# A change to a kernel

A Trainium2 kernel in raw Bass. Each change is traced through the code before it is run; then its result is given, and at the end why.

## The inputs

From the reference program:

~~~python
D_MODEL = 1024
BATCH = 1
SEQ = 2048
DEPTH = 1
DEC_BATCH = 1
DEC_SEQ = 64
PAST_LEN = 1024
CHUNK = 64
N_BRANCH = 4
W_BR = D_MODEL // 2
GMLP_CHUNK = 128
GMLP_HEADS = 4
GMLP_HD = W_BR // GMLP_HEADS
CONV_K = 31
POOL_WINDOWS = (2, 4, 8, 16)
POOL_GROUPS = len(POOL_WINDOWS)
POOL_GD = W_BR // POOL_GROUPS
POOL_STATE = max(POOL_WINDOWS) - 1
SHORT_K = 3
N_PARTS = 12
N_IN = N_PARTS * W_BR + N_BRANCH * D_MODEL
SPLITS = tuple(W_BR * i for i in range(1, N_PARTS + 1))
EPS = 1e-6
kernel_name = 'hybrid_gated_branch_streaming_step'
_drawn_inputs = setup_inputs
def setup_inputs(seed: int = 0) -> dict:
    key = jax.random.key(seed)
    ks = jax.random.split(key, 22)
    n = jax.random.normal
    f32 = jnp.float32
    return {
        'x_prompt': n(ks[0], (BATCH, SEQ, D_MODEL), f32),
        'x_sample': n(ks[1], (DEC_BATCH, DEC_SEQ, D_MODEL), f32),
        'state_conformer_conv': 0.5 * n(ks[2], (DEPTH, DEC_BATCH, CONV_K - 1, W_BR), f32),
        'state_pool': n(ks[3], (DEPTH, DEC_BATCH, POOL_STATE, W_BR), f32),
        'state_short_conv': 0.5 * n(ks[4], (DEPTH, DEC_BATCH, SHORT_K - 1, W_BR), f32),
        'g_pre': 1.0 + 0.05 * n(ks[5], (DEPTH, D_MODEL), f32),
        'g_post': 1.0 + 0.05 * n(ks[6], (DEPTH, D_MODEL), f32),
        'w_in': n(ks[7], (DEPTH, D_MODEL, N_IN), f32) * D_MODEL ** -0.5,
        'b_gate': 0.02 * n(ks[8], (DEPTH, N_BRANCH * D_MODEL), f32),
        'ln_v_g': 1.0 + 0.05 * n(ks[9], (DEPTH, W_BR), f32),
        'ln_v_b': 0.02 * n(ks[10], (DEPTH, W_BR), f32),
        'w_s': n(ks[11], (DEPTH, GMLP_HEADS, GMLP_CHUNK, GMLP_CHUNK), f32) * GMLP_CHUNK ** -0.5,
        'b_s': 1.0 + 0.1 * n(ks[12], (DEPTH, GMLP_HEADS, GMLP_CHUNK), f32),
        'conv_b_w': n(ks[13], (DEPTH, CONV_K, W_BR), f32) * CONV_K ** -0.5,
        'conv_b_bias': 0.02 * n(ks[14], (DEPTH, W_BR), f32),
        'ln_b_g': 1.0 + 0.05 * n(ks[15], (DEPTH, W_BR), f32),
        'ln_b_b': 0.02 * n(ks[16], (DEPTH, W_BR), f32),
        'pool_w': n(ks[17], (DEPTH, POOL_GROUPS, POOL_GD, POOL_GD), f32) * POOL_GD ** -0.5,
        'pool_scale': 1.0 + 0.1 * n(ks[18], (DEPTH, W_BR), f32),
        'conv_d_w': n(ks[19], (DEPTH, SHORT_K, W_BR), f32) * SHORT_K ** -0.5,
        'w_branch': n(ks[20], (DEPTH, N_BRANCH, W_BR, D_MODEL), f32) * W_BR ** -0.5,
        'w_out': n(ks[21], (DEPTH, D_MODEL, D_MODEL), f32) * D_MODEL ** -0.5,
    }
def setup_inputs(seed=0):
    import zlib
    import numpy as np
    out = dict(_drawn_inputs(seed))
    spreads = {}
    factors = {'state_short_conv': 8.768,
     'b_gate': 8.0,
     'ln_v_b': 2.725,
     'conv_b_bias': 6.788,
     'ln_b_g': 3.954,
     'ln_b_b': 23.286,
     'state_pool': 3.302,
     'pool_scale': 3.015,
     'b_s': 3.374}
    for name, (base, spread) in spreads.items():
        noise = np.random.default_rng([zlib.crc32(name.encode()), seed]).standard_normal(out[name].shape)
        drawn = base * np.exp(spread * noise) if base else spread * noise
        out[name] = __import__('jax').numpy.asarray(drawn.astype(out[name].dtype))
    for name, factor in factors.items():
        out[name] = (out[name] * factor).astype(out[name].dtype)
    return out
~~~

## The kernel

This version passes the check below. Parts that the changes do not touch are left out, as marked.

~~~python
import concourse.bass as bass
from concourse import mybir
F32 = mybir.dt.float32
F32R = mybir.dt.float32r
ALU = mybir.AluOpType
ACT = mybir.ActivationFunctionType
P = 128
DM = 1024
WB = 512
SEQ = 2048
DEC = 64
KT = DM // P
CT = WB // P
# ... lines 14 to 16 left out
SH = 2
EPS = 1e-6
BLK = 512
TPB = BLK // P
NBLK = SEQ // BLK
WMAX = BLK + DEC
RING = 4
# ... lines 24 to 35 left out
SEVEN = [("M", 4), ("G0", 4), ("D", 8), ("G1", 4), ("G2", 4), ("Z", 2), ("G3", 4)]
PAIRS = [(n, q) for n, c in SEVEN for q in range(c)]
# ... lines 38 to 48 left out
CHUNKS = 8
TOK = 2
N1 = WMAX - TOK * P
SEVEN0 = 2
NH = 2 * NPAIR
NH_ALL = NH + 2 * NB
HW = WB // 2
# ... lines 56 to 107 left out
def is_seven(j):
    return j >= SEVEN0
# ... lines 110 to 118 left out
def chunk_stream():
# ... lines 120 to 123 left out
    for j in range(SEVEN0, NBLK):
# ... lines 125 to 140 left out
        for p, (name, q) in enumerate(PAIRS):
            pair_at[j, p] = len(stream), counted
            g = PAIR_TILE[p]
            srcs = [("main", g, 0), ("sum", p, 1), ("sum", p, 2), ("sum", p, 0), ("main", g, 1), ("sum", p, 3),
# ... lines 145 to 147 left out
            for src in srcs:
                counted += 1
                put(src, ("chunk", counted))
# ... lines 151 to 157 left out
STREAM, STREAM_DONE, PAIR_AT, UNIT_AT = chunk_stream()
NS = len(STREAM)
TURN = (NS - 1) % CHUNKS // 2 + 1
def build(nc, x_t, x_rows, w_main, w_half, w_branch, cols, rows, bs_rows, ws_t, mask_t, pool_w, ident_in,
          st_conv, st_pool, st_short, y_t, y_rows, conv_p, pool_p, short_p, conv_s, pool_s,
          short_s, v_s):
    at = [0]
    def sb(name, shape, dt=F32, addr=None):
        n = 4
        for s in shape[1:]:
            n *= s
        if addr is None:
            addr = at[0]
# ... lines 171 to 181 stand in the diff
    out1_at = [out_at + CT * WMAX * 4, out_at + 3 * CT * WMAX * 4]
    raw_at = at[0]
    w_raw = [sb(f"w_raw{s}", [P, DM]) for s in range(RING)]
    g_tok = sb("g_tok", [P, DM], addr=raw_at)
    y_g = sb("y_g", [P, TOK, DM], addr=raw_at + DM * 4)
    pair_at = at[0]
    w_pair = [sb(f"w_pair{s}", [P, 2, DM], F32R) for s in range(RING)]
    w_near = sb("w_near", [P, RING, 2, DM], F32R, addr=pair_at)
    w_hi, w_lo = [w[:, 0, :] for w in w_pair], [w[:, 1, :] for w in w_pair]
    chunk = [sb(f"chunk{c}", [P, 2, WB], F32R, addr=pair_at + c * 2 * WB * 4) for c in range(CHUNKS)]
    s_parts = nc.dram_tensor("s_parts", (NPAIR + NB, 2, P, 4, 2, HW), F32).ap()
    split_main = nc.dram_tensor("split_main", (MAIN, P, 2, DM), F32).ap()
# ... lines 194 to 197 left out
    mg_lo, mg_hi = (sb(n, [P, CT, WMAX], F32R, addr=at[0] - o) for n, o in
# ... lines 199 to 201 left out
    a = at[0]
    merged = sb("merged", [P, KT, WMAX])
    yT = sb("yT", [P, KT, WMAX], addr=a)
    y_nat = sb("y_nat", [P, TPB, DM], addr=a)
    g_half = [sb("g_half0", [P, WB], addr=a + TPB * DM * 4)]
    v_n = sb("v_n", [P, BLK // P + 1, WB], addr=a)
# ... lines 208 to 239 left out
    h_row = sb("h_row", [P, WMAX], addr=a)
    sq_y = sb("sq_y", [P, WMAX], addr=a + EL * 4)
    sum_lo = sb("sum_lo", [P, WMAX], F32R, addr=a + EL * 4)
    g_half.append(sb("g_half1", [P, WB], addr=at[0]))
    tmp = sb("tmp", [P, WMAX])
    diag_at = at[0]
    diag_hi = sb("diag_hi", [P, BLK // P + 1, P], F32R)
    sum_hi = sb("sum_hi", [P, WMAX], F32R, addr=at[0] - (BLK // P + 1) * P * 4)
# ... lines 248 to 252 left out
    bs_at = at[0]
# ... lines 254 to 256 left out
    poolw = sb("poolw", [P, CT, P], addr=at[0])
# ... lines 258 to 261 left out
    smp_g, smp_c, smp_d = (sb(f"smp_{n}", [P, CT, w]) for n, w in (("g", CH), ("c", PH), ("d", SH)))
    stats = sb("stats", [P, 8, 6])
    mv = sb("mv", [P, 8, 2])
    msq = sb("msq", [P, 8])
    rstd = sb("rstd", [P, 8])
# ... lines 267 to 273 stand in the diff
        if j == NBLK - 1:
            t_at = [raw_at + n * part for n in range(3)] + [xr_at + n * part for n in (1, 2, 3)] + [diag_at, xr_at]
            t4_late = sb("t4_late", [P, CT, hw], F32R, addr=bs_at)
            assert part <= 2 * (BLK // P + 1) * P * 4
# ... lines 278 to 285 stand in the diff
    side = nc.alloc_psum_tensor("side", [P, 2, 1024], F32).ap()
    sem = nc.alloc_semaphore
    w_landed = [sem(f"w_landed{s}") for s in range(RING)]
    w_hi_done, w_lo_done = sem("w_hi_done"), sem("w_lo_done")
    first_loaded = sem("first_loaded")
    ones_set, xg_hi_done, xg_ready = sem("ones_set"), sem("xg_hi_done"), sem("xg_ready")
    pre_ready, raw_sig_ready = sem("pre_ready"), sem("raw_sig_ready")
    split_stored = [sem(f"split_stored{s}") for s in range(RING)]
    const_loaded, const_ready, halo_zeroed = sem("const_loaded"), sem("const_ready"), sem("halo_zeroed")
    acc_done = sem("acc_done")
    acc_free = [sem(f"acc_free{s}") for s in range(2)]
    side_done, side_free = sem("side_done"), sem("side_free")
    z_sig_ready, sig_used = sem("z_sig_ready"), sem("sig_used")
    cpy_used, ext_used = sem("cpy_used"), sem("ext_used")
    vn_ready, pooled_ready, sums_ready = sem("vn_ready"), sem("pooled_ready"), sem("sums_ready")
    res_ready, merge_ready = sem("res_ready"), sem("merge_ready")
    xs_ready, h_hi_done, h_ready = sem("xs_ready"), sem("h_hi_done"), sem("h_ready")
    h_odd_ready = sem("h_odd_ready")
    sq_ready, sumsq_ready, diag_ready = sem("sq_ready"), sem("sumsq_ready"), sem("diag_ready")
    msq_ready, rstd_ready = sem("msq_ready"), sem("rstd_ready")
    ln_ready, lnsig_ready = sem("ln_ready"), sem("lnsig_ready")
    x_loaded = [sem(f"x_loaded{b}") for b in range(KT // 2)]
    o_done, o_taken = sem("o_done"), sem("o_taken")
    xn_loaded, dec_loaded = [sem(f"xn_loaded{h}") for h in range(2)], sem("dec_loaded")
    xres_loaded, y_ready, y_stored = sem("xres_loaded"), sem("y_ready"), sem("y_stored")
    lnv_loaded = sem("lnv_loaded")
    ln_used = sem("ln_used")
    far_landed = [sem(f"far_landed{s}") for s in range(RING)]
    tok_ready, tok_stored = sem("tok_ready"), sem("tok_stored")
    s_loaded = [sem(f"s_loaded{b}") for b in range(5)]
    s_summed, s_hi_done = sem("s_summed"), sem("s_hi_done")
# ... lines 317 to 323 stand in the diff
        return WMAX if j == NBLK - 1 else BLK
    def tiles(j):
        return [(0, WMAX // 2), (WMAX // 2, WMAX // 2)] if j == NBLK - 1 else [(0, BLK)]
    def n_tok(j):
        return BLK // P + (1 if j == NBLK - 1 else 0)
    def rows_of(t):
        return DEC if t == BLK // P else P
    def accv(s, j):
        if j == NBLK - 1:
            return acc[:, s, :, 0:WMAX // 2]
        return acc[:, s, 0, :]
# ... lines 335 to 341 left out
    def pieces(j, hist):
        out = []
        for t0, n, c0 in segments(j, hist):
            for b, (a0, m) in enumerate(tiles(j)):
                lo, hi = max(t0, a0), min(t0 + n, a0 + m)
                if lo < hi:
                    out.append((lo, hi - lo, c0 + lo - t0, b, lo - a0))
# ... lines 349 to 362 left out
    def half(j):
        return width(j) // 2
    def quarters(j):
        hw = half(j)
        return [zc[c][:, t * hw:(t + 1) * hw] for c in range(2) for t in range(2)]
    def banks(j, p):
        hw = half(j)
        if p >= 0 and PAIRS[p][0] == "D" and PAIRS[p][1] % 2:
            return [side[:, n // 2, n % 2 * 512:n % 2 * 512 + hw] for n in range(4)]
        return [acc[:, n // 2, n % 2, 0:hw] for n in range(4)]
# ... lines 373 to 375 left out
        return side[:, m % 2, :].rearrange("p (a n) -> p a n", a=2)[:, :, 0:WMAX // 2]
    def gp(j, p):
        return p if j == SEVEN0 else NPAIR + NB + p
    def chunk_no(j, p):
        return PAIR_AT[j, p][1]
# ... lines 381 to 386 stand in the diff
        if p < 0:
            return sum(sigs_of(*pair) for pair in PAIRS) + NB + p
        n = sum(sigs_of(*pair) for pair in PAIRS[:p])
        return n if j == SEVEN0 else n + NB + sum(sigs_of(*pair) for pair in PAIRS)
# ... lines 391 to 403 left out
    def rows_view(a, t0, n):
        return a[t0 * P:(t0 + n) * P, :].rearrange("(t p) c -> p t c", p=P)
    def out_bank(j, n):
        if n < CT:
            return acc[:, n // 2, n % 2, :]
        k = SIDE["P", j + 1] if j < NBLK - 1 else 0
        return side[:, (k + n // 2) % 2, n % 2 * 512:n % 2 * 512 + 512]
    def x_home(j):
        return xr if j == 0 else h_x
# ... lines 413 to 425 left out
    def _(sp):
# ... lines 427 to 430 left out
        def split_store(u, dst, n):
            sp.wait_ge(w_lo_done, u + 1)
            sp.dma_start(dst, f(w_pair[u % RING])[:, :, 0:n]).then_inc(split_stored[u % RING], 16)
        def s_load(h):
# ... lines 435 to 439 left out
            if h == NH:
                sp.wait_ge(xs_ready, KT * (SEVEN0 + 1))
# ... lines 442 to 467 left out
        for u, (name, r) in enumerate(units):
# ... lines 469 to 482 left out
            if u == RING - 1:
                for dst, src in [(bs_bc[:, :, :], bs_rows.partition_broadcast(P)),
                                 (ws[:, :, :], ws_t), (tmp[:, 0:P], mask_t), (poolw[:, :, :], pool_w),
                                 (smp_g[:, :, :], st_conv), (smp_c[:, :, :], st_pool), (smp_d[:, :, :], st_short)]:
                    sp.dma_start(dst, src).then_inc(const_loaded, 16)
# ... lines 488 to 497 left out
        def load_chunk(n):
            if n < CHUNKS:
                sp.wait_ge(acc_done, SEVEN0 * UPB + SEVEN_AT - RING + n // 2 + 1)
            else:
                of, count = STREAM_DONE[n - CHUNKS]
                sp.wait_ge(acc_done if of == "unit" else chunk_done, count)
            sp.dma_start(f(chunk[n % CHUNKS]), chunk_source(*STREAM[n])).then_inc(chunk_landed[n % CHUNKS], 16)
# ... lines 505 to 526 left out
        for m in (0, 1, 4, 2, 5, 3, 6, 7):
            if m < RING:
                slot = (m + TURN) % RING
                sp.wait_ge(chunk_done, last_chunk(slot))
                sp.dma_start(f(w_near)[:, slot, :, :], split_rows(MAIN0["O"] + m)).then_inc(w_landed[slot], 16)
            else:
                sp.wait_ge(chunk_done, chunk_no(NBLK - 1, NPAIR - 1) + 6)
                sp.dma_start(f(w_far)[:, m - RING, :, :], split_rows(MAIN0["O"] + m)).then_inc(far_landed[m - RING], 16)
# ... lines 535 to 540 left out
    def _(pool):
        def lo(u, n):
            pool.wait_ge(w_hi_done, u + 1)
            s = u % RING
            pool.tensor_tensor(w_lo[s][:, 0:n], w_raw[s][:, 0:n], f(w_hi[s])[:, 0:n],
                               ALU.subtract).then_inc(w_lo_done, 1)
        def tick(u):
            if u + AHEAD < UPB:
                lo(u + AHEAD, unit_tiles(u + AHEAD) * P)
# ... lines 550 to 588 left out
        def h_part(j, k):
            pool.wait_ge(h_hi_done, j * KT + k + 1)
            if is_seven(j):
                pool.wait_ge(t_summed, 4 * (j - SEVEN0) + (2 if k < CT else 4))
            w = width(j)
# ... lines 594 to 604 stand in the diff
                    power(TPB)
                if (name, r) in (("G2", 9), ("G3", 3)):
                    power(TPB + 1)
                if name == "O":
                    h_part(1, r)
                sum_steps(u)
        for j in range(1, NBLK):
            last = j == NBLK - 1
            if is_seven(j):
                if j == SEVEN0:
                    pool.wait_ge(acc_done, SEVEN0 * UPB)
# ... lines 616 to 618 left out
                if j == SEVEN0:
# ... lines 620 to 644 left out
    def _(act):
# ... lines 646 to 649 left out
        def tick(j, u, r, like):
            if j or isinstance(u, int) and u + AHEAD >= UPB:
                return
            s = (r + AHEAD) % RING
            n = unit_tiles(like + AHEAD) * P
            if not isinstance(u, int) or u >= 1:
                act.wait_ge(acc_done, u)
            stored = (u - r) * (16 // RING) + (r + AHEAD) // RING * 16
            if not isinstance(u, int) or stored:
                act.wait_ge(split_stored[s], stored)
            act.wait_ge(w_landed[s], (u - r) * (16 // RING) + ((r + AHEAD) // RING + 1) * 16)
            act.activation(w_hi[s][:, 0:n], w_raw[s][:, 0:n], ACT.Copy).then_inc(w_hi_done, 1)
# ... lines 662 to 669 left out
        def t_cast(j, t):
            act.wait_ge(t_summed, 4 * (j - SEVEN0) + (1, 3, 2, 4).index(t) + 1)
            act.activation(t_hi[j, t][:, :, :], t_sum[j, t][:, :, :], ACT.Copy).then_inc(t_hi_done, 1)
        def copy_p1(j, p):
            if p == 0:
                act.wait_ge(sig_used, 64 * j + 8)
            if -NB < p < 0 or p > 0 and PAIRS[p - 1][0] in "MDZ":
                act.wait_ge(pair_used, 2 * gp(j, p))
            elif p or j > SEVEN0:
                act.wait_ge(pair_sig, sigs_before(j, p))
            act.wait_ge(chunk_done, chunk_no(j, p) + 1)
            act.activation(quarters(j)[3], banks(j, p)[0], ACT.Copy).then_inc(p1_copied, 1)
        def ln_sigmoid(j, c):
            act.wait_ge(ln_ready, j * CT + c + 1)
            if c >= 2:
                act.wait_ge(ln_used, CT * (j - SEVEN0) + c - 1)
            act.activation(ext[c % 2][:, 0:width(j)], cb[:, c, 0:width(j)], ACT.Sigmoid,
                           bias=c1("ln_b", c), scale=c1("ln_g", c)).then_inc(lnsig_ready, 1)
        def seven_pairs(j):
            w = width(j)
            for p, (name, q) in enumerate(PAIRS):
# ... lines 691 to 696 left out
                if (name, q) == ("G0", 0) and j == NBLK - 1:
                    act.activation(t4_late[:, :, :], f(t_hi[j, 4])[:, :, :], ACT.Copy).then_inc(t_hi_done, 1)
                if name == "M" or name == "D" and q % 2:
                    act.wait_ge(pair_summed, 6 * gp(j, p) + 6)
                    act.activation(sig[0][:, 0:w], zc[1][:, 0:w], ACT.Sigmoid).then_inc(pair_sig, 1)
                elif name != "D":
                    for t in range(2):
                        bias = 0.0 if name == "Z" else c1("b_gate", BRANCHES[GATED[name][0]] * KT + gate_unit(p, t))
                        if p:
                            act.wait_ge(pair_used, 2 * gp(j, p) - 1 + t)
                        act.wait_ge(pair_summed, 6 * gp(j, p) + 5 + t)
# ... lines 708 to 722 left out
        def load_x_rows(j, h):
            act.dma_start(x_half[h][:, :, :], rows_view(x_rows, j * TPB + 2 * h, 2)).then_inc(xn_loaded[h], 16)
            if h and j == NBLK - 2:
                for n in range(4):
                    act.dma_start(x_dec[n][0:DEC, :], x_rows[SEQ:SEQ + DEC, n * HW:(n + 1) * HW]).then_inc(dec_loaded, 16)
# ... lines 728 to 737 left out
        def h_part(j, k):
            act.wait_ge(xs_ready, j * KT + k + 1)
            w = width(j)
            act.activation(h_hi[:, k, 0:w], x_home(j)[:, k, 0:w], ACT.Copy).then_inc(h_hi_done, 1)
        for dst, src in [(col[:, :], cols), (ident[:, :], ident_in)]:
            act.dma_start(dst, src).then_inc(first_loaded, 16)
# ... lines 744 to 760 left out
        for j in range(NBLK):
# ... lines 762 to 764 left out
            for c in range(NB if seven_b(j) else 0):
                p = c - NB
                copy_p1(j, p)
                act.wait_ge(pair_summed, 6 * gp(j, p) + 5)
                act.activation(sig[0][:, 0:width(j)], zc[0][:, 0:width(j)], ACT.Sigmoid).then_inc(pair_sig, 1)
            if seven_b(j):
                act.wait_ge(pair_used, 2 * gp(j, 0))
                for dst, src in [(lnv_g_bc, rows[0:WB]), (lnv_b_bc, rows[WB:2 * WB])]:
                    act.dma_start(dst, src.partition_broadcast(P)).then_inc(lnv_loaded, 16)
# ... lines 774 to 778 left out
            for r in range(0 if seven_b(j) else 8):
                u = u0 + r
                tick(j, u, r, u)
                if j == 0 and r < EARLY:
                    done(u)
                    act.activation(raw(u), acc[:, r % 2, 0, :], ACT.Copy).then_inc(acc_free[r % 2], 1)
# ... lines 785 to 798 left out
            for r in range(4):
# ... lines 800 to 802 left out
                if last and r == 3:
                    act.activation(v_smp[0:DEC, :], acc[0:DEC, 1, 0, :], ACT.Copy).then_inc(acc_free[1], 1)
# ... lines 805 to 905 left out
            if last:
# ... lines 907 to 910 left out
                act.dma_start(g_tok[:, :], rows[2 * WB:2 * WB + DM].partition_broadcast(P)).then_inc(xres_loaded, 16)
                act.wait_ge(states_ready, 1)
                for dst, src in [(conv_p, halo_g), (pool_p, halo_c), (short_p, halo_d),
                                 (conv_s, smp_g), (pool_s, smp_c), (short_s, smp_d)]:
                    act.dma_start(dst, src[:, :, :]).then_inc(states_stored, 16)
# ... lines 916 to 951 left out
    def _(dve):
        msqs = [0]
        def rstd_sum(j, k, half=False):
# ... lines 955 to 964 left out
        def rstd_diag(j, half=False, split=True):
# ... lines 966 to 978 left out
        def rstd_rows(j, k, half=False, split=True):
# ... lines 980 to 1004 left out
        def t_low(j, t, casts):
            dve.wait_ge(t_hi_done, 4 * (j - SEVEN0) + casts)
            dve.tensor_tensor(t_lo[j, t][:, :, :], t_sum[j, t][:, :, :], f(t_hi[j, t])[:, :, :],
                               ALU.subtract).then_inc(t_lo_done, 1)
        def t_sums(j):
            hw = half(j)
# ... lines 1011 to 1022 left out
        def y_part(n):
# ... lines 1024 to 1028 left out
            dve.tensor_tensor(x, x, y, ALU.add).then_inc(y_ready, 1)
        def ready_at(s, half):
            dve.wait_ge(acc_free[s], half + 1)
        def result(j, buf, c, semaphore=None, before=None):
            w = width(j)
            hi = out_hi[buf][:, bass.ds(c, 1), 0:w].rearrange("p o w -> p (o w)")
            lo = out_lo[buf][:, bass.ds(c, 1), 0:w].rearrange("p o w -> p (o w)")
# ... lines 1036 to 1040 left out
            dve.tensor_tensor(lo, tmp[:, 0:w], f(hi), ALU.subtract).then_inc(res_ready, 1)
        def conv_step(j, t):
            dve.drain()
            for c in range(CT):
                for t0, n, c0 in segments(j, CH):
                    src = glu[:, c, bass.ds(c0 - CH + t, n)]
                    dst = cb[:, c, t0:t0 + n]
# ... lines 1048 to 1056 left out
        def w_low(u):
# ... lines 1058 to 1066 left out
        for k in range(1, KT):
            dve.wait_ge(sq_ready, k + 1)
            dve.drain()
            dve.tensor_tensor(sq_x[:, 0:BLK], merged[:, 0, 0:BLK] if k == 1 else sq_x[:, 0:BLK],
                              merged[:, k, 0:BLK], ALU.add)
# ... lines 1072 to 1082 left out
        def h_odd(k):
            dve.wait_ge(h_hi_done, k + 1)
            dve.tensor_tensor(h_lo[:, k, 0:BLK], xr[:, k, 0:BLK], f(h_hi)[:, k, 0:BLK],
# ... lines 1086 to 1091 left out
        for j in range(NBLK):
            last = j == NBLK - 1
            ub = j * UPB
            w = width(j)
            dve.wait_ge(acc_done, ub + (0 if seven_b(j) else 2))
            dve.drain()
# ... lines 1098 to 1125 stand in the diff
                        dve.drain().then_inc(acc_free[s], NB)
                if p == NPAIR - 1:
# ... lines 1128 to 1133 stand in the diff
                dve.wait_ge(pair_sig, sigs_before(j, p) + 1)
                dve.drain()
                for t0, n, c0 in segments(j, CH):
                    dve.tensor_tensor(glu[:, c, c0:c0 + n], zc[1][:, t0:t0 + n], sig[0][:, t0:t0 + n], ALU.mult)
                dve.drain().then_inc(pair_used, 2)
# ... lines 1139 to 1196 left out
            dve.tensor_scalar(msq[:, 0:TPB], mv[:, 0:TPB, 1], EPS, None, ALU.add).then_inc(msq_ready, 1)
# ... lines 1198 to 1206 left out
            if last:
# ... lines 1208 to 1212 left out
                dve.tensor_scalar(msq[0:DEC, 0:1], mv[0:DEC, TPB, 1:2], EPS, None, ALU.add).then_inc(msq_ready, 1)
# ... lines 1214 to 1222 left out
            def pool_chunk(c):
# ... lines 1224 to 1227 left out
                for s in range(c + 1):
                    d = 1 << s
                    lo = 2 * d - 1
                    dst = bufs[s % 2]
# ... lines 1232 to 1352 left out
            def merge(ph, start, end, conv_at=None, after=(), before=()):
# ... lines 1354 to 1356 left out
                def body(i):
                    for r in range(2):
                        m = i * 2 + r
                        half = i * 2 + (u0 // 2 + r)
                        ready_at(0, half)
                        dve.wait_ge(acc_done, i * 4 + (u0 + 2 * r + 2))
                        dst = merged[:, bass.ds(m, 1), 0:w].rearrange("p o w -> p (o w)")
# ... lines 1364 to 1393 left out
            def seven_merge(p, t):
                name, q = PAIRS[p]
                m = gate_unit(p, t)
                dve.wait_ge(chunk_done, chunk_no(j, p) + 8 + t)
# ... lines 1398 to 1501 left out
            def split_merged(m):
                b, c = m // CT, m % CT
                src, hi, lo = merged[:, m, 0:w], merged_hi[b][:, c, 0:w], merged_lo[b][:, c, 0:w]
                dve.tensor_copy(hi, src)
                dve.drain()
                dve.tensor_tensor(lo, src, f(hi), ALU.subtract).then_inc(merge_ready, 1)
            if not is_seven(j):
                merge(0, 0, 4, conv_at=6)
            def body_d(i, par):
# ... lines 1511 to 1515 left out
                half = u // 2 + 2 * i
# ... lines 1517 to 1523 left out
                for tap in range(3):
                    for t0, m, c0 in segments(j, SH):
                        src, dst = e[:, c0 - SH + tap:c0 - SH + tap + m], tmp[:, t0:t0 + m]
# ... lines 1527 to 1558 left out
            def seven_d(i):
# ... lines 1560 to 1569 left out
                for tap in range(3):
                    for t0, m, c0 in segments(j, SH):
                        src, dst = e[:, c0 - SH + tap:c0 - SH + tap + m], tmp[:, t0:t0 + m]
# ... lines 1573 to 1665 left out
        def y_pair(m, job):
# ... lines 1667 to 1669 left out
            dve.tensor_tensor(x_end[:, m:m + 2, :], x_end[:, m:m + 2, :], yT[:, m:m + 2, 0:N1],
                              ALU.add).then_inc(y_ready, 1)
        def tok_half(t, hf):
            dve.wait_ge(acc_done, NU + 2 * t + hf + 1)
            dve.bn_stats(stats[:, 2 * t + hf, :], acc[:, t, hf, :])
            if hf:
# ... lines 1676 to 1680 left out
                dve.tensor_scalar(msq[:, 0:1], msq[:, 0:1], EPS, None, ALU.add).then_inc(msq_ready, 1)
# ... lines 1682 to 1684 left out
        def tok_end(t):
            dve.wait_ge(rstd_ready, msqs[0])
            dve.drain()
            for hf in range(2):
                s = slice(hf * WB, (hf + 1) * WB)
                dve.scalar_tensor_tensor(y_g[:, t, s], y_g[:, t, s], rstd[:, 0:1], x_tok[:, t, s],
                                         ALU.mult, ALU.add).then_inc(tok_ready, 1)
        j = NBLK - 1
        k = SIDE["Y", NBLK]
        rstd_rows(j, k, half=True)
# ... lines 1695 to 1709 left out
    def _(pe):
        def landed(n):
            pe.wait_ge(chunk_landed[n % CHUNKS], 16 * (n // CHUNKS) + 16)
# ... lines 1713 to 1717 left out
        def run_unit(j, u, half, r, rhs_hi, rhs_lo, nk, per_k=None):
            s, slot = r % 2, r % RING
            if not isinstance(half, int) or half >= 1:
                pe.wait_ge(acc_free[s], half)
# ... lines 1722 to 1807 left out
        def early_unit(u):
# ... lines 1809 to 1812 left out
            for k in range(KT):
# ... lines 1814 to 1819 left out
                for n, (wt, mv_) in enumerate([(w_hi, xg_hi), (w_hi, xg_lo), (w_lo, xg_hi)]):
                    ins = pe.matmul(acc[:, s, 0, 0:BLK], wt[slot][:, k * P:(k + 1) * P], mv_(k),
                                    start=(k == 0 and n == 0), stop=(k == KT - 1 and n == 2))
            ins.then_inc(acc_done, 1)
        for j in range(NBLK):
            last = j == NBLK - 1
            w = width(j)
# ... lines 1827 to 1834 stand in the diff
                summed = STREAM[n][0] == "sum"
                for k in range(CT):
                    for c, (w_part, r_part) in enumerate(((0, 0), (0, 1), (1, 0))):
                        at_half = w_part * HW + k % 2 * P
                        w_k = wt[:, k // 2, at_half:at_half + P] if summed else wt[:, w_part, k * P:(k + 1) * P]
                        ins = pe.matmul(bank, w_k, rhs[r_part][:, k, :],
                                        start=(k == 0 and c == 0), stop=(k == CT - 1 and c == 2))
                ins.then_inc(chunk_done, 1)
            def b_pairs():
                for c in range(NB):
                    p = c - NB
                    n, g, bank = PAIR_AT[j, p][0], gp(j, p), banks(j, p)
# ... lines 1847 to 1849 left out
                    else:
                        pe.wait_ge(pair_summed, 6 * g - 2)
                    product(n, h11, bank[0])
                    if c == 0:
                        pe.wait_ge(t_lo_done, 4 * (j - SEVEN0) + 4)
                    else:
                        pe.wait_ge(pair_summed, 6 * g - 1)
                    product(n + 1, tt[2], bank[1])
                    if c == 0:
                        pe.wait_ge(acc_free[1], ub // 2)
                    else:
                        pe.wait_ge(pair_summed, 6 * g)
# ... lines 1862 to 1865 left out
                    pe.wait_ge(p1_copied, g + 1)
                    product(n + 4, h21, bank[0])
                    pe.wait_ge(pair_summed, 6 * g + 1)
                    product(n + 5, h22, bank[1])
                    pe.wait_ge(pair_summed, 6 * g + 2)
# ... lines 1871 to 1948 left out
            def gated(ph, start, end, job=None):
                b = OUTBUF[ph]
                def body(i, u, half):
                    for r in (0, 2):
# ... lines 1953 to 1955 left out
                        run_unit(j, u + r + 1, half + r // 2, r + 1, out_hi[b], out_lo[b], CT)
# ... lines 1957 to 1962 left out
            def branch_unit(n, b, m):
                landed(n)
                wt = chunk[n % CHUNKS]
                for k in range(CT):
                    for c, (w_part, rhs) in enumerate(((0, out_hi[b]), (0, out_lo[b]), (1, out_hi[b]))):
                        for t, (t0, m_) in enumerate(tiles(j)):
                            ins = pe.matmul(side[:, m % 2, t * 512:t * 512 + m_], wt[:, w_part, k * P:(k + 1) * P],
                                            rhs[:, k, t0:t0 + m_],
                                            start=(k == 0 and c == 0), stop=(k == CT - 1 and c == 2))
                ins.then_inc(chunk_done, 1)
            def l_job(k, n):
                slot_free(k)
                pe.wait_ge(sums_ready, n)
                for t0, m in side_pieces(j):
                    for c, part in enumerate((sum_hi, sum_lo)):
                        ins = pe.matmul(side[:, k % 2, t0:t0 + m], ones[:, :], part[:, t0:t0 + m],
                                        start=(c == 0), stop=(c == 1))
                ins.then_inc(side_done, 1)
            def seven_pairs():
                u0, kl, kh = ub + SEVEN_AT, SIDE["L", j], SIDE.get(("H", j + 1))
# ... lines 1983 to 1988 stand in the diff
                    elif same:
                        pe.wait_ge(pair_summed, 6 * g - 2)
# ... lines 1991 to 2007 stand in the diff
                            l_job(kl, 2 * j + 1)
                        elif q == 2:
                            pe.wait_ge(sums_ready, 2 * j + 2)
                            sum_job(j, kl + 1, sq_y, mean_wb[:, 0:1])
                        else:
                            row_job(j, kl + 2)
                    if name == "G3" and q == 2 and not last:
                        pe.wait_ge(pair_used, 2 * g)
# ... lines 2016 to 2031 stand in the diff
                            pe.wait_ge(res_ready, 16 * j + 4 * ph + 4)
                        for t in range(2):
                            pe.wait_ge(pair_used, 2 * g - 1 + t)
                            if (name, q) == ("G0", 0):
# ... lines 2036 to 2038 left out
                            if name == "G3" and q == 2 and not last and t == kh % 2:
                                pe.wait_ge(side_free, kh + 1)
                            branch_unit(n + 7 + t, OUTBUF[ph], gate_unit(p, t))
            def body4(i, u, half):
                for r in range(4):
                    run_unit(j, u + r, half + r // 2, r, h_hi, h_lo, KT)
            if is_seven(j):
# ... lines 2046 to 2068 left out
            def out_weights(u, k):
# ... lines 2070 to 2076 left out
                if k < RING:
                    slot = (k + TURN) % RING
                    pe.wait_ge(w_landed[slot], (SEVEN0 * UPB + SEVEN_AT) * (16 // RING) + 16)
# ... lines 2080 to 2082 left out
            def bank_free(u, n):
                if n % 2 == 0 and n < CT:
                    pe.wait_ge(acc_free[n // 2], u // 2)
                elif n % 2 == 0:
                    if not last:
                        pe.wait_ge(side_free, SIDE["P", j + 1])
                    if is_seven(j):
                        slot = n // 2 % 2 if last else (SIDE["P", j + 1] + n // 2) % 2
                        pe.wait_ge(pair_used, 2 * gp(j, NPAIR) - 1 + slot)
            def out_step(u, k, banks, wt):
                for n in banks:
                    if k == 0:
                        bank_free(u, n)
                    bank = out_bank(j, n)
# ... lines 2097 to 2108 left out
            def out_unit(u, k):
                wt = out_weights(u, k)
                pe.wait_ge(merge_ready, j * KT + k + 1)
                out_step(u, k, range(KT), wt)
            def out_first(u):
                wt = out_weights(u, 0)
# ... lines 2115 to 2117 left out
            def tok_tile(t, jobs=()):
                jobs = dict(jobs)
                pe.wait_ge(acc_free[t], NU // 2)
                for hf in range(2):
                    for k in range(KT):
                        wt = w_near[:, (k + TURN) % RING, :, :] if k < RING else w_far[:, k % RING, :, :]
# ... lines 2124 to 2203 left out
    ins, args = {}, []
# ... lines 2205 to 2219 left out
~~~

## The check

Each version is built for the chip and then run in the instruction-level simulator with its race detector on. The run must end, and the outputs must be finite and agree with the reference within bounds. A version can fail by a data race, a semaphore race, a deadlock, NaN or inf, wrong values, a read of memory that it has not written, or a refusal by the build. The simulator fills memory that was never written with NaN and refuses most reads of bytes that still belong to an earlier tile.

## Change 1, to the kernel above

~~~diff
--- before.py
+++ after.py
@@ -171,11 +171,12 @@
             at[0] += (n + 31) // 32 * 32
         return nc.alloc_sbuf_tensor_at(name, list(shape), dt, offset=addr).ap()
     at[0] = (nc.sbuf_base + 31) // 32 * 32
-    h_hi = sb("h_hi", [P, KT, WMAX], F32R)
-    w_far = sb("w_far", [P, RING, 2, DM], F32R, addr=at[0] - KT * WMAX * 4)
-    diag = sb("diag", [P, BLK // P + 1, P], addr=at[0] - KT * WMAX * 4 + RING * 2 * DM * 4)
-    h_x = sb("h_x", [P, KT, WMAX], addr=at[0])
-    h_lo = sb("h_lo", [P, KT, WMAX], F32R)
+    h_at = at[0]
+    h_both = sb("h_both", [P, 2, KT, WMAX], F32R)
+    h_hi, h_lo = h_both[:, 0, :, :], h_both[:, 1, :, :]
+    w_far = sb("w_far", [P, RING, 2, DM], F32R, addr=h_at)
+    diag = sb("diag", [P, BLK // P + 1, P], addr=h_at + RING * 2 * DM * 4)
+    h_x = sb("h_x", [P, KT, WMAX], addr=h_at + KT * WMAX * 4)
     out_at = at[0]
     out_hi = [sb(f"out_hi{b}", [P, CT, WMAX], F32R) for b in range(2)]
     out_lo = [sb(f"out_lo{b}", [P, CT, WMAX], F32R) for b in range(2)]
@@ -267,7 +268,7 @@
     rstd_hi = sb("rstd_hi", [P, 8], F32R)
     rstd_lo = sb("rstd_lo", [P, 8])
     nhalf = sb("nhalf", [P, 8])
-    t_hi, t_lo, t_sum = {}, {}, {}
+    t_hi, t_lo, t_sum, t_both = {}, {}, {}, {}
     for j in range(SEVEN0, NBLK):
         hw = (WMAX if j == NBLK - 1 else BLK) // 2
         part = CT * hw * 4
@@ -278,8 +279,13 @@
         else:
             t_at = [raw_at + n * part for n in range(4)] + [xr_at + n * part for n in range(4)]
         for n, t in enumerate((1, 2, 3, 4)):
-            t_hi[j, t] = sb(f"t_hi{j}_{t}", [P, CT, hw], F32R, addr=t_at[2 * n])
-            t_lo[j, t] = sb(f"t_lo{j}_{t}", [P, CT, hw], F32R, addr=t_at[2 * n + 1])
+            t_both[j, t] = None
+            if j < NBLK - 1:
+                t_both[j, t] = sb(f"t_both{j}_{t}", [P, 2, CT, hw], F32R, addr=t_at[2 * n])
+                t_hi[j, t], t_lo[j, t] = t_both[j, t][:, 0, :, :], t_both[j, t][:, 1, :, :]
+            else:
+                t_hi[j, t] = sb(f"t_hi{j}_{t}", [P, CT, hw], F32R, addr=t_at[2 * n])
+                t_lo[j, t] = sb(f"t_lo{j}_{t}", [P, CT, hw], F32R, addr=t_at[2 * n + 1])
             t_sum[j, t] = sb(f"t_sum{j}_{t}", [P, CT, hw], addr=t_at[2 * n + 1])
     assert at[0] <= nc.sbuf_usable_end, (at[0], nc.sbuf_usable_end)
     acc = nc.alloc_psum_tensor("acc", [P, 2, 2, 512], F32).ap()
@@ -317,7 +323,7 @@
     s_lo_done, s_stored = sem("s_lo_done"), [sem(f"s_stored{b}") for b in range(4)]
     t_summed, t_hi_done, t_lo_done = sem("t_summed"), sem("t_hi_done"), sem("t_lo_done")
     chunk_landed = [sem(f"chunk_landed{c}") for c in range(CHUNKS)]
-    chunk_done, p1_copied = sem("chunk_done"), sem("p1_copied")
+    chunk_done, p1_copied, p1_low_added = sem("chunk_done"), sem("p1_copied"), sem("p1_low_added")
     pair_summed, pair_sig, pair_used = sem("pair_summed"), sem("pair_sig"), sem("pair_used")
     states_ready, states_stored, v_stored = sem("states_ready"), sem("states_stored"), sem("v_stored")
     def width(j):
@@ -381,6 +387,11 @@
     def gate_unit(p, t):
         name, q = PAIRS[p]
         return 2 * q + t
+    def is_wide(j, p):
+        return j == SEVEN0 and p >= 0 and PAIRS[p][0] == "G3"
+    def wide_low(j, p, b):
+        hw = half(j)
+        return acc[:, b // 2, b % 2, hw:2 * hw]
     def sigs_of(name, q):
         return q % 2 if name == "D" else 1 if name == "M" else 2
     def sigs_before(j, p):
@@ -594,11 +605,13 @@
             pool.tensor_tensor(h_lo[:, k, 0:w], x_home(j)[:, k, 0:w], f(h_hi)[:, k, 0:w], ALU.subtract).then_inc(h_ready, 1)
         pool.wait_ge(w_lo_done, 2)
         lo(2, DM)
+        lo(3, DM)
         power(TPB + 1)
         for name, count in SECTIONS:
             for r in range(count):
                 u = UNIT0[name] + r
-                tick(u)
+                if u:
+                    tick(u)
                 if name == "B" and 2 <= r < 6:
                     h_part(0, 2 * (r - 2))
                 if (name, r) == ("C", 1):
@@ -1098,28 +1111,7 @@
             dve.tensor_copy(glu[:, :, 0:CH], halo_g[:, :, :])
             if last:
                 dve.tensor_copy(glu[:, :, CH + BLK:2 * CH + BLK], smp_g[:, :, :])
-            def pair_sums(p, between=None):
-                n, g = chunk_no(j, p), gp(j, p)
-                bank = banks(j, p)
-                c11, c12, c21, c22 = quarters(j)
-                dve.wait_ge(p1_copied, g + 1)
-                dve.wait_ge(chunk_done, n + 2)
-                dve.tensor_tensor(c12, bank[1], c22, ALU.add).then_inc(pair_summed, 1)
-                dve.wait_ge(chunk_done, n + 3)
-                dve.drain()
-                dve.tensor_tensor(c21, bank[2], c12, ALU.add).then_inc(pair_summed, 1)
-                if between:
-                    between()
-                dve.wait_ge(chunk_done, n + 5)
-                dve.tensor_tensor(c11, bank[0], c22, ALU.add)
-                dve.drain()
-                dve.tensor_tensor(c12, bank[3], c12, ALU.add)
-                dve.tensor_tensor(c22, bank[3], c21, ALU.add).then_inc(pair_summed, 2)
-                dve.wait_ge(chunk_done, n + 6)
-                dve.drain()
-                dve.tensor_tensor(c12, bank[1], c12, ALU.add).then_inc(pair_summed, 1)
-                dve.wait_ge(chunk_done, n + 7)
-                dve.tensor_tensor(c21, bank[2], c21, ALU.add).then_inc(pair_summed, 1)
+            def pairs_end(p):
                 if p == -1:
                     dve.drain().then_inc(acc_done, 2 * NB)
                     for s in range(2):
@@ -1128,6 +1120,67 @@
                     dve.drain().then_inc(acc_done, SEVEN_UNITS)
                     for s in range(2):
                         dve.drain().then_inc(acc_free[s], SEVEN_UNITS // 2)
+            def add_low(dst, p, b):
+                dve.drain()
+                return dve.tensor_tensor(dst, wide_low(j, p, b), dst, ALU.add)
+            def wide_pair_sums(p, between=None):
+                n, g = chunk_no(j, p), gp(j, p)
+                bank = banks(j, p)
+                c11, c12, c21, c22 = quarters(j)
+                dve.wait_ge(p1_copied, g + 1)
+                add_low(c22, p, 0).then_inc(p1_low_added, 1)
+                dve.wait_ge(chunk_done, n + 2)
+                dve.drain()
+                dve.tensor_tensor(c12, bank[1], c22, ALU.add)
+                add_low(c12, p, 1).then_inc(pair_summed, 1)
+                dve.wait_ge(chunk_done, n + 3)
+                dve.drain()
+                dve.tensor_tensor(c21, bank[2], c12, ALU.add)
+                add_low(c21, p, 2).then_inc(pair_summed, 1)
+                if between:
+                    between()
+                dve.wait_ge(chunk_done, n + 5)
+                dve.tensor_tensor(c11, bank[0], c22, ALU.add)
+                dve.drain()
+                dve.tensor_tensor(c12, bank[3], c12, ALU.add)
+                dve.tensor_tensor(c22, bank[3], c21, ALU.add)
+                add_low(c11, p, 0)
+                dve.tensor_tensor(c12, wide_low(j, p, 3), c12, ALU.add)
+                dve.tensor_tensor(c22, wide_low(j, p, 3), c22, ALU.add).then_inc(pair_summed, 2)
+                dve.wait_ge(chunk_done, n + 6)
+                dve.drain()
+                dve.tensor_tensor(c12, bank[1], c12, ALU.add)
+                add_low(c12, p, 1).then_inc(pair_summed, 1)
+                dve.wait_ge(chunk_done, n + 7)
+                dve.tensor_tensor(c21, bank[2], c21, ALU.add)
+                add_low(c21, p, 2).then_inc(pair_summed, 1)
+                pairs_end(p)
+            def pair_sums(p, between=None):
+                if is_wide(j, p):
+                    wide_pair_sums(p, between)
+                    return
+                n, g = chunk_no(j, p), gp(j, p)
+                bank = banks(j, p)
+                c11, c12, c21, c22 = quarters(j)
+                dve.wait_ge(p1_copied, g + 1)
+                dve.wait_ge(chunk_done, n + 2)
+                dve.tensor_tensor(c12, bank[1], c22, ALU.add).then_inc(pair_summed, 1)
+                dve.wait_ge(chunk_done, n + 3)
+                dve.drain()
+                dve.tensor_tensor(c21, bank[2], c12, ALU.add).then_inc(pair_summed, 1)
+                if between:
+                    between()
+                dve.wait_ge(chunk_done, n + 5)
+                dve.tensor_tensor(c11, bank[0], c22, ALU.add)
+                dve.drain()
+                dve.tensor_tensor(c12, bank[3], c12, ALU.add)
+                dve.tensor_tensor(c22, bank[3], c21, ALU.add).then_inc(pair_summed, 2)
+                dve.wait_ge(chunk_done, n + 6)
+                dve.drain()
+                dve.tensor_tensor(c12, bank[1], c12, ALU.add).then_inc(pair_summed, 1)
+                dve.wait_ge(chunk_done, n + 7)
+                dve.tensor_tensor(c21, bank[2], c21, ALU.add).then_inc(pair_summed, 1)
+                pairs_end(p)
             for c in range(NB if seven_b(j) else 0):
                 p = c - NB
                 pair_sums(p)
@@ -1827,8 +1880,21 @@
             ub = j * UPB
             hw = half(j)
             h11, h21, h22 = ([h[:, c0:c0 + CT, t0:t0 + hw] for h in (h_hi, h_lo)]
+                             + [h_both[:, :, c0:c0 + CT, t0:t0 + hw]]
                              for c0, t0 in ((0, 0), (CT, 0), (CT, hw)))
-            tt = {n: [t_hi[j, n], t_lo[j, n]] for n in range(1, 5)} if is_seven(j) else {}
+            tt = {n: [t_hi[j, n], t_lo[j, n], t_both[j, n]] for n in range(1, 5)} if is_seven(j) else {}
+            def wide_product(n, rhs, b):
+                landed(n)
+                wt = chunk[n % CHUNKS]
+                summed = STREAM[n][0] == "sum"
+                both = acc[:, b // 2, b % 2, 0:2 * hw].rearrange("p (a n) -> p a n", a=2)
+                for k in range(CT):
+                    at_half = k % 2 * P
+                    w_top = wt[:, k // 2, at_half:at_half + P] if summed else wt[:, 0, k * P:(k + 1) * P]
+                    w_low = wt[:, k // 2, HW + at_half:HW + at_half + P] if summed else wt[:, 1, k * P:(k + 1) * P]
+                    pe.matmul(both, w_top, rhs[2][:, :, k, :], start=(k == 0), stop=False)
+                    ins = pe.matmul(both[:, 0, :], w_low, rhs[0][:, k, :], start=False, stop=(k == CT - 1))
+                ins.then_inc(chunk_done, 1)
             def product(n, rhs, bank):
                 landed(n)
                 wt = chunk[n % CHUNKS]
@@ -1983,6 +2049,11 @@
                 for p, (name, q) in enumerate(PAIRS):
                     n, g = PAIR_AT[j, p][0], gp(j, p)
                     bank = banks(j, p)
+                    def one(n, rhs, b):
+                        if is_wide(j, p):
+                            wide_product(n, rhs, b)
+                        else:
+                            product(n, rhs, bank[b])
                     same = (name, q) != ("G1", 0) and (name != "D" or q == 0)
                     if p == 0:
                         pe.wait_ge(acc_free[0], u0 // 2)
@@ -1991,17 +2062,17 @@
                     else:
                         pe.wait_ge(pair_summed, 6 * g - 6)
                         pe.wait_ge(pair_used, 2 * gp(j, PAIRS.index(("D", 0))))
-                    product(n, h11, bank[0])
+                    one(n, h11, 0)
                     if p == 0:
                         pe.wait_ge(t_lo_done, 4 * (j - SEVEN0) + 4)
                     elif same:
                         pe.wait_ge(pair_summed, 6 * g - 1)
-                    product(n + 1, tt[2], bank[1])
+                    one(n + 1, tt[2], 1)
                     if p == 0:
                         pe.wait_ge(acc_free[1], u0 // 2)
                     elif same:
                         pe.wait_ge(pair_summed, 6 * g)
-                    product(n + 2, tt[3], bank[2])
+                    one(n + 2, tt[3], 2)
                     if name == "G2" and q:
                         pe.wait_ge(pair_used, 2 * g)
                         if q == 1:
@@ -2016,16 +2087,18 @@
                         row_job(j + 1, kh)
                     if name == "M":
                         m_job(q)
-                    product(n + 3, tt[1], bank[3])
+                    one(n + 3, tt[1], 3)
                     pe.wait_ge(p1_copied, g + 1)
-                    product(n + 4, h21, bank[0])
+                    if is_wide(j, p):
+                        pe.wait_ge(p1_low_added, q + 1)
+                    one(n + 4, h21, 0)
                     pe.wait_ge(pair_summed, 6 * g + 1)
-                    product(n + 5, h22, bank[1])
+                    one(n + 5, h22, 1)
                     pe.wait_ge(pair_summed, 6 * g + 2)
                     if last and (name, q) == ("D", 0):
                         pe.wait_ge(t_hi_done, 4 * (j - SEVEN0) + 5)
                         tt[4][0] = t4_late
-                    product(n + 6, tt[4], bank[2])
+                    one(n + 6, tt[4], 2)
                     if name[0] == "G":
                         ph = GATED[name][0]
                         if q == 0:
~~~

### Trace

**Step 1. The hunks.**
- SBUF: `h_hi`, `h_lo` become halves of `h_both`; `w_far`, `diag`, `h_x` are addressed from `h_at`.
- `t_both` dict; for j = 2, `t_hi`/`t_lo` become halves of `t_both[j, t]`.
- New semaphore `p1_low_added`.
- `is_wide` (j = 2, pairs "G3"); `wide_low` names columns hw:2·hw of an `acc` bank.
- GpSimd: `lo(3, DM)` added before `power(TPB + 1)`; `tick(0)` removed.
- VectorE: `pairs_end`, `add_low`, `wide_pair_sums`.
- TensorE: `wide_product`, `one`, and a wait on `p1_low_added`.

**Step 2. Addresses.** KT·WMAX·4 = 8·576·4 = 18432. Before: `h_hi` at h_at, `w_far` at h_at, `diag` at h_at+32768, `h_x` and `h_lo` at h_at+18432, end h_at+36864. After: `h_both` half 1 starts at +18432 and the tensor ends at +36864; the three aliases get the same numbers. For j = 2, part = 4·256·4 = 4096, and `t_at[2n+1] = t_at[2n] + part` for n = 0..3 (raw+0/+1, raw+2/+3, xr+0/+1, xr+2/+3 parts). `t_both` half 1 therefore lies on the old `t_lo`, which `t_sum` aliases. No byte moves and `at[0]` does not grow.

**Step 3. Who writes the new names?** `h_both[:, 0]` is written by ScalarE `h_part`, and `h_both[:, 1]` by GpSimd `h_part` and `h_odd`, all through views of `h_both`. `t_both` halves are written by `t_cast` and `t_low`. The wide read `rhs[2][:, :, k, :]` covers the bytes of `rhs[0][:, k, :]` and `rhs[1][:, k, :]`, which `product` read at the same point in TensorE's stream, under the same `t_lo_done` wait at p = 0. For j = 3, `t_both` is None and `is_wide` is false, so it is never indexed.

**Step 4. GpSimd `lo(3, DM)`.** `tick(u)` calls `lo(u + AHEAD, unit_tiles(u + AHEAD) * P)`. With `lo(2, DM)` just before, `lo(3)` replaces `tick(0)` when AHEAD = 3; ScalarE's `tick` waits `acc_done >= u` before overwriting slot (r+AHEAD) % 4, which is the slot of unit u−1 exactly when AHEAD = 3. The count of `w_lo_done` is then unchanged. Can the earlier wait `w_hi_done >= 4` hang because it now precedes `power(TPB + 1)`? The increment comes from ScalarE `tick(0, 0, 0, 0)`, whose printed waits are `w_landed[3] >= 16` only (stored = 0, u = 0). What ScalarE waits on before that tick, the body of `power`, and `unit_tiles(3)` are left out.

**Step 5. Indices.** PAIRS holds 4+4+8+4+4+2+4 = 30 pairs; G3 is p = 26..29, q = 0..3, and g = p for j = 2. `banks(2, p)` returns `acc[:, n//2, n%2, 0:256]`, matching `acc[:, b//2, b%2, ...]` in `wide_product` and `wide_low`. `both` is [128, 2, 256] = 512 fp32 = one 2 KiB bank, and the moving operand is 2×256 = 512 columns, at the limit for one matmul. Both operands are F32R in SBUF; dim 0 is the partition step.

**Step 6. Accumulation bits.** At k = 0 `start=True` writes all 512 columns. The Trainium skill, "PSUM — Partial Sum Buffer", states that such a matmul clears the bank's written-bits and sets them on the columns it writes. The second matmul, `start=False`, adds onto columns 0:256; k = 1..3 add onto both halves. Columns 0:256 end as w_hi·r_hi + w_lo·r_hi and 256:512 as w_hi·r_lo, the three terms of `product`. Weight slices: summed w_part 0 is `at_half`, w_part 1 is `HW + at_half`, as in `product`. The low half never sees `stop=True`; the same page states that this flag has no effect. How the check treats a stop on a narrower output is not printed.

**Step 7. Arithmetic.** With Pi = main + low: c22 = P1 after the ScalarE copy and `add_low(c22, p, 0)`; c12 = P2 + c22; c21 = P3 + c12; c11 = P5 + c22, issued before c22 is overwritten; c12 += P4; c22 = P4main + c21 + P4low; c12 += P6; c21 += P7. Each product gets both halves once. Increments of `pair_summed`: 1+1+2+1+1 = 6. Each instruction has one PSUM input.

**Step 8. VectorE against itself.** `add_low` drains first. `c12 += wide_low 3` and `c22 += wide_low 3` follow the drain in `add_low(c11, p, 0)`, which comes after the last writes of c12 and c22. `c12 += bank[1]` follows a drain. `c21 += bank[2]` reads a c21 written before several drains. `c11 = bank[0] + c22` reads c22 written before the drain after `chunk_done >= n+2`. The write of c22 after its read by c11 has the drain between them.

**Step 9. VectorE reads against TensorE completion.** `add_low(c22, p, 0)` waits `p1_copied >= g+1`, raised by the ScalarE copy that waited `chunk_done >= n+1`; the copy's read of bank 0 is finished, so the two engines do not share the bank. Banks 1, 2 wait n+2, n+3; banks 0 and 3 wait n+5; banks 1, 2 again n+6, n+7. `chunk_done` sits on the last matmul; the Trainium skill, "TensorE: Matmul & The Clock Gate", states that matmuls end in program order.

**Step 10. TensorE overwrites against VectorE reads,** g = 26 (base 156). Product n+4 into bank 0: `p1_low_added >= q+1`, one increment per wide pair, values 1..4 for q = 0..3. It is waited after n+3 is issued and needs only n+1, so no cycle. n+5 into bank 1 waits 157, on `add_low(c12, p, 1)`, the last reader. n+6 waits 158, on `add_low(c21, p, 2)`. Next pair g = 27: bank 0 waits 6·27−2 = 160, raised (+2) by `c22 += wide_low 3`, which follows `add_low(c11, p, 0)` with no drain between. Could the bank 0 read still be running? The PSUM page states VectorE's queue is strict FIFO, and the increment fires at completion of the later instruction; two 256-column instructions stream between that read and the increment. Bank 1 waits 161, bank 2 waits 162, both on the closing `add_low`; bank 3 follows the 162 wait on TensorE.

**Step 11. The low columns at entry and exit.** At p = 26 the waits 154, 155, 156 cover pair 25's readers. Does anything live in `acc` columns 256:512? The printed side jobs (`branch_unit`, `l_job`) write `side`; the bodies of `row_job` and `sum_job` are left out. At p = 29 `pairs_end` drains before raising `acc_free`, which `bank_free` waits on. ScalarE's sigmoids wait 6g+5 (c11, c12 final) and 6g+6 (c21, c22 final). The next `copy_p1` into c22 waits `pair_sig`, which follows 6g+6.

**Step 12. Forecast.** No fault follows from the printed lines. The riskiest new access is VectorE's read of bank 0's low half before product n+4 overwrites it, closed by `pe.wait_ge(p1_low_added, q + 1)`. Remaining risk: the moved `lo(3, DM)` with unprinted neighbours, the check's handling of the two-shape accumulation group, and the undrained ordering at count 160. A pass is expected.

Verdict before the run: it passes the check (chance of passing: 80 in 100).

### Result

The version passed the check.

## Why change 1 passed

A near version read memory that it had not written, or went out of bounds:

~~~text
RuntimeError: Attempt to read data for sbuf tensor h_both_54 (id: 11) accessed memory that's potentially conflicting with
  - h_hi_49 (line 172, 
~~~

From that version to this one:

~~~diff
--- before.py
+++ after.py
@@ -172,10 +172,10 @@
         return nc.alloc_sbuf_tensor_at(name, list(shape), dt, offset=addr).ap()
     at[0] = (nc.sbuf_base + 31) // 32 * 32
-    h_hi = sb("h_hi", [P, KT, WMAX], F32R)
-    w_far = sb("w_far", [P, RING, 2, DM], F32R, addr=at[0] - KT * WMAX * 4)
-    diag = sb("diag", [P, BLK // P + 1, P], addr=at[0] - KT * WMAX * 4 + RING * 2 * DM * 4)
-    h_x = sb("h_x", [P, KT, WMAX], addr=at[0])
-    h_lo = sb("h_lo", [P, KT, WMAX], F32R)
-    h_both = sb("h_both", [P, 2, KT, WMAX], F32R, addr=at[0] - 2 * KT * WMAX * 4)
+    h_at = at[0]
+    h_both = sb("h_both", [P, 2, KT, WMAX], F32R)
+    h_hi, h_lo = h_both[:, 0, :, :], h_both[:, 1, :, :]
+    w_far = sb("w_far", [P, RING, 2, DM], F32R, addr=h_at)
+    diag = sb("diag", [P, BLK // P + 1, P], addr=h_at + RING * 2 * DM * 4)
+    h_x = sb("h_x", [P, KT, WMAX], addr=h_at + KT * WMAX * 4)
     out_at = at[0]
     out_hi = [sb(f"out_hi{b}", [P, CT, WMAX], F32R) for b in range(2)]
@@ -280,7 +280,11 @@
             t_at = [raw_at + n * part for n in range(4)] + [xr_at + n * part for n in range(4)]
         for n, t in enumerate((1, 2, 3, 4)):
-            t_hi[j, t] = sb(f"t_hi{j}_{t}", [P, CT, hw], F32R, addr=t_at[2 * n])
-            t_lo[j, t] = sb(f"t_lo{j}_{t}", [P, CT, hw], F32R, addr=t_at[2 * n + 1])
-            t_both[j, t] = sb(f"t_both{j}_{t}", [P, 2, CT, hw], F32R, addr=t_at[2 * n]) if j < NBLK - 1 else None
+            t_both[j, t] = None
+            if j < NBLK - 1:
+                t_both[j, t] = sb(f"t_both{j}_{t}", [P, 2, CT, hw], F32R, addr=t_at[2 * n])
+                t_hi[j, t], t_lo[j, t] = t_both[j, t][:, 0, :, :], t_both[j, t][:, 1, :, :]
+            else:
+                t_hi[j, t] = sb(f"t_hi{j}_{t}", [P, CT, hw], F32R, addr=t_at[2 * n])
+                t_lo[j, t] = sb(f"t_lo{j}_{t}", [P, CT, hw], F32R, addr=t_at[2 * n + 1])
             t_sum[j, t] = sb(f"t_sum{j}_{t}", [P, CT, hw], addr=t_at[2 * n + 1])
     assert at[0] <= nc.sbuf_usable_end, (at[0], nc.sbuf_usable_end)
~~~

The change could most easily have broken where `wide_product` reads both halves in one operand, `rhs[2][:, :, k, :]`, under the names `h_both` and `t_both`. The deciding rule is the checker's, as the check and the message state it: the simulator refuses most reads of bytes that still belong to another tensor.

In the near version `h_both` was a second tensor laid over `h_hi` and `h_lo` at `at[0] - 2 * KT * WMAX * 4`. ScalarE's `h_part` wrote within the first 18432 bytes as `h_hi`, and no line wrote under `h_both`. The message names this pair: a read of `h_both_54` conflicting with `h_hi_49`. The reader is likely the first wide product, `one(n, h11, 0)` at p = 26, j = 2.

The line `h_hi, h_lo = h_both[:, 0, :, :], h_both[:, 1, :, :]` makes every writer of `h_hi` and `h_lo` write through `h_both`. The matching line for `t_hi[j, t], t_lo[j, t]` does the same for `t_both`; that alias would likely have been refused next (not run). The aliases `h_x` and `t_sum` remain, but GpSimd's `h_part` and VectorE's `t_low` rewrite those bytes under the new names first. The aliases `w_far` and `diag` remain too: `w_far` is loaded only after the products of block 3 that read `h_hi` and `h_lo`, and the writers of `diag` are left out.

Both versions use the same addresses, so the fault is one of ownership in the checker. No chip run is shown.

The trace in hindsight. Step 3 decided it: the writers of both halves go through views of `h_both` and `t_both`. Step 4 rested on left-out lines: `AHEAD`, `unit_tiles(3)`, `power`, and ScalarE's earlier waits; the run ended, so the moved `lo(3, DM)` does not hang. Step 6 left the stop on `both[:, 0, :]` open; the check accepted it. Step 3 took unprinted writers and readers of these bytes on trust; step 11 lacked `row_job` and `sum_job`. The race detector raised nothing at count 160 (step 10); that settles the simulator only, and the chip is not run.

To carry over. When a change reads two buffers as one wider operand, check that the instructions last writing those bytes write through views of that same tensor; the simulator refuses most reads of a second allocation at the same address while its bytes were last written under the other name.
